# Merge phase: reordered prologue and first two pipeline steps across the DMA, tensor, scalar and vector queues

A Trainium2 kernel in raw Bass, reviewed for correctness before it was run.

## The reference

~~~python
import math
import jax, jax.numpy as jnp
from jax import lax
import numpy as np
D_MODEL = 1024
BATCH = 1
SEQ = 2048
DEPTH = 1
CHUNK = 64
ROPE_THETA = 10000.0
A_HEADS = 8
A_KV_HEADS = 2
A_HEAD_DIM = 64
A_WINDOW = 128
A_WINDOW_CHUNKS = A_WINDOW // CHUNK
B_HEADS = 4
B_HEAD_DIM = 64
B_V_DIM = 2 * B_HEAD_DIM
Q_BLOCK = 128
N_GROUPS = 4
EXPERTS_PER_GROUP = 8
N_EXPERTS = N_GROUPS * EXPERTS_PER_GROUP
TOP_K = 2
EXPERT_FF = 512
ALPHA = (2.0 * DEPTH) ** 0.25
BETA = (8.0 * DEPTH) ** -0.25
LN_EPS = 1e-5
RMS_EPS = 1e-5
NEG_INF = -1e30
A_Q_W = A_HEADS * A_HEAD_DIM
A_KV_W = A_KV_HEADS * A_HEAD_DIM
B_QK_W = B_HEADS * 2 * B_HEAD_DIM
B_V_W = B_HEADS * B_V_DIM
GATE_W = 2 * D_MODEL
IN_SIZES = [A_Q_W, A_KV_W, A_KV_W, B_QK_W, B_QK_W, B_V_W, GATE_W]
IN_W = sum(IN_SIZES)
IN_SPLITS = [int(v) for v in np.cumsum(IN_SIZES[:-1])]
kernel_name = 'hybrid_swa_sink_diffattn_hmoe_deepnorm'
def layer_norm(x, g, b):
    xf = x.astype(jnp.float32)
    mu = jnp.mean(xf, -1, keepdims=True)
    var = jnp.mean(jnp.square(xf - mu), -1, keepdims=True)
    y = (xf - mu) * lax.rsqrt(var + LN_EPS) * g.astype(jnp.float32) + b.astype(jnp.float32)
    return y.astype(x.dtype)
def rope_tables(positions, dim):
    inv = 1.0 / (ROPE_THETA ** (jnp.arange(0, dim, 2, dtype=jnp.float32) / dim))
    ang = positions.astype(jnp.float32)[..., None] * inv
    return jnp.cos(ang)[:, :, None, :], jnp.sin(ang)[:, :, None, :]
def apply_rope(x, cos, sin):
    xf = x.astype(jnp.float32)
    x1, x2 = jnp.split(xf, 2, axis=-1)
    return jnp.concatenate([x1 * cos - x2 * sin, x2 * cos + x1 * sin], -1).astype(x.dtype)
def window_chunks(t, n):
    nc = t.shape[1]
    pad = [(0, 0), (0, 0)] + [(0, 0)] * (t.ndim - 2)
    parts = []
    for s in range(n - 1, -1, -1):
        pad[1] = (s, 0)
        parts.append(jnp.pad(t[:, :nc - s], pad))
    return jnp.concatenate(parts, axis=2)
def swa_sink_attention(q, k, v, sinks):
    b, s, _, d = q.shape
    nc = s // CHUNK
    grp = A_HEADS // A_KV_HEADS
    qc = q.reshape(b, nc, CHUNK, A_KV_HEADS, grp, d)
    kb = window_chunks(k.reshape(b, nc, CHUNK, A_KV_HEADS, d), A_WINDOW_CHUNKS)
    vb = window_chunks(v.reshape(b, nc, CHUNK, A_KV_HEADS, d), A_WINDOW_CHUNKS)
    sc = jnp.einsum('bnqkgd,bnjkd->bnkgqj', qc, kb).astype(jnp.float32) * (d ** -0.5)
    shift = A_WINDOW_CHUNKS - 1 - jnp.arange(A_WINDOW_CHUNKS * CHUNK) // CHUNK
    valid = jnp.arange(nc)[:, None] >= shift[None, :]
    sc = jnp.where(valid[None, :, None, None, None, :], sc, NEG_INF)
    sink = sinks.astype(jnp.float32).reshape(1, 1, A_KV_HEADS, grp, 1, 1)
    m = jnp.maximum(jnp.max(sc, -1, keepdims=True), sink)
    e = jnp.exp(sc - m)
    p = e / (jnp.sum(e, -1, keepdims=True) + jnp.exp(sink - m))
    o = jnp.einsum('bnkgqj,bnjkd->bnqkgd', p.astype(v.dtype), vb)
    return o.reshape(b, s, A_HEADS * d)
def diff_attention(q, k, v, lam, subln_g, lambda_init):
    b, s, h, _, d = q.shape
    nb = s // Q_BLOCK
    q_blocks = jnp.moveaxis(q.reshape(b, nb, Q_BLOCK, h, 2, d), 1, 0)
    key_chunk = jnp.arange(s) // CHUNK
    scale = d ** -0.5
    def block(args):
        qb, i = args
        sc = jnp.einsum('bqhmd,bshmd->bhmqs', qb, k).astype(jnp.float32) * scale
        q_chunk = (i * Q_BLOCK + jnp.arange(Q_BLOCK)) // CHUNK
        mask = key_chunk[None, :] <= q_chunk[:, None]
        p = jax.nn.softmax(jnp.where(mask, sc, NEG_INF), axis=-1)
        a = p[:, :, 0] - lam * p[:, :, 1]
        return jnp.einsum('bhqs,bshe->bqhe', a.astype(v.dtype), v)
    o = lax.map(block, (q_blocks, jnp.arange(nb)))
    o = jnp.moveaxis(o, 0, 1).reshape(b, s, h, B_V_DIM)
    of = o.astype(jnp.float32)
    of = of * lax.rsqrt(jnp.mean(jnp.square(of), -1, keepdims=True) + RMS_EPS)
    of = of * subln_g.astype(jnp.float32) * (1.0 - lambda_init)
    return of.astype(v.dtype).reshape(b, s, h * B_V_DIM)
def hierarchical_moe(x, w_group, b_group, w_router, b_router, w_gate_up, w_down):
    b, s, dm = x.shape
    t = b * s
    xt = x.reshape(t, dm)
    glog = (xt @ w_group + b_group).astype(jnp.float32)
    pg = jax.nn.softmax(glog, -1)
    gsel = jnp.argmax(glog, -1)
    pg_sel = jnp.take_along_axis(pg, gsel[:, None], 1)[:, 0]
    elog = (xt @ w_router + b_router).astype(jnp.float32).reshape(t, N_GROUPS, EXPERTS_PER_GROUP)
    elog = jnp.take_along_axis(elog, gsel[:, None, None], 1)[:, 0]
    pe = jax.nn.softmax(elog, -1)
    topv, topi = lax.top_k(pe, TOP_K)
    wts = pg_sel[:, None] * topv / jnp.sum(topv, -1, keepdims=True)
    eid = (gsel[:, None] * EXPERTS_PER_GROUP + topi).reshape(-1)
    order = jnp.argsort(eid)
    tok = order // TOP_K
    sizes = jnp.bincount(eid, length=N_EXPERTS).astype(jnp.int32)
    xs = xt[tok]
    hgu = lax.ragged_dot(xs, w_gate_up, sizes)
    g, u = jnp.split(hgu, 2, axis=-1)
    ys = lax.ragged_dot(jax.nn.silu(g) * u, w_down, sizes)
    ys = ys * wts.reshape(-1)[order][:, None].astype(ys.dtype)
    out = jnp.zeros((t, dm), ys.dtype).at[tok].add(ys)
    return out.reshape(b, s, dm)
def setup_inputs(seed: int = 0) -> dict:
    key = jax.random.key(seed)
    ks = jax.random.split(key, 24)
    L, D = DEPTH, D_MODEL
    f32 = jnp.float32
    nrm = lambda k, shape, std: (jax.random.normal(k, shape, f32) * std)
    x = jax.random.normal(ks[0], (BATCH, SEQ, D), f32)
    offs = jax.random.randint(ks[1], (BATCH, 1), 0, 1024, dtype=jnp.int32)
    positions = (jnp.arange(SEQ, dtype=jnp.int32)[None, :] + offs).astype(jnp.int32)
    return {
        'x': x,
        'positions': positions,
        'w_in': nrm(ks[2], (L, D, IN_W), D ** -0.5),
        'b_gate': nrm(ks[3], (L, GATE_W), 0.02),
        'sinks': nrm(ks[4], (L, A_HEADS), 0.5),
        'lambda_q1': nrm(ks[5], (L, B_HEAD_DIM), 0.1),
        'lambda_k1': nrm(ks[6], (L, B_HEAD_DIM), 0.1),
        'lambda_q2': nrm(ks[7], (L, B_HEAD_DIM), 0.1),
        'lambda_k2': nrm(ks[8], (L, B_HEAD_DIM), 0.1),
        'subln_g': 1.0 + nrm(ks[9], (L, B_V_DIM), 0.02),
        'w_proj_a': nrm(ks[10], (L, A_Q_W, D), BETA * A_Q_W ** -0.5),
        'w_proj_b': nrm(ks[11], (L, B_V_W, D), BETA * B_V_W ** -0.5),
        'w_out': nrm(ks[12], (L, D, D), BETA * D ** -0.5),
        'ln1_g': 1.0 + nrm(ks[13], (L, D), 0.02),
        'ln1_b': nrm(ks[14], (L, D), 0.02),
        'w_group': nrm(ks[15], (L, D, N_GROUPS), D ** -0.5),
        'b_group': nrm(ks[16], (L, N_GROUPS), 0.01),
        'w_router': nrm(ks[17], (L, D, N_EXPERTS), D ** -0.5),
        'b_router': nrm(ks[18], (L, N_EXPERTS), 0.01),
        'w_gate_up': nrm(ks[19], (L, N_EXPERTS, D, 2 * EXPERT_FF), D ** -0.5),
        'w_down': nrm(ks[20], (L, N_EXPERTS, EXPERT_FF, D), BETA * EXPERT_FF ** -0.5),
        'ln2_g': 1.0 + nrm(ks[21], (L, D), 0.02),
        'ln2_b': nrm(ks[22], (L, D), 0.02),
    }
def reference(x, positions, w_in, b_gate, sinks, lambda_q1, lambda_k1, lambda_q2, lambda_k2,
              subln_g, w_proj_a, w_proj_b, w_out, ln1_g, ln1_b, w_group, b_group, w_router,
              b_router, w_gate_up, w_down, ln2_g, ln2_b):
    b, s, _ = x.shape
    cos, sin = rope_tables(positions, A_HEAD_DIM)
    for l in range(DEPTH):
        h = x
        proj = h @ w_in[l]
        aq, ak, av, bq, bk, bv, gpre = jnp.split(proj, IN_SPLITS, axis=-1)
        aq = apply_rope(aq.reshape(b, s, A_HEADS, A_HEAD_DIM), cos, sin)
        ak = apply_rope(ak.reshape(b, s, A_KV_HEADS, A_HEAD_DIM), cos, sin)
        av = av.reshape(b, s, A_KV_HEADS, A_HEAD_DIM)
        oa = swa_sink_attention(aq, ak, av, sinks[l])
        lambda_init = 0.8 - 0.6 * math.exp(-0.3 * l)
        lam = (jnp.exp(jnp.sum(lambda_q1[l].astype(jnp.float32) * lambda_k1[l].astype(jnp.float32)))
               - jnp.exp(jnp.sum(lambda_q2[l].astype(jnp.float32) * lambda_k2[l].astype(jnp.float32)))
               + lambda_init)
        bq = apply_rope(bq.reshape(b, s, 2 * B_HEADS, B_HEAD_DIM), cos, sin).reshape(b, s, B_HEADS, 2, B_HEAD_DIM)
        bk = apply_rope(bk.reshape(b, s, 2 * B_HEADS, B_HEAD_DIM), cos, sin).reshape(b, s, B_HEADS, 2, B_HEAD_DIM)
        bv = bv.reshape(b, s, B_HEADS, B_V_DIM)
        ob = diff_attention(bq, bk, bv, lam, subln_g[l], lambda_init)
        ga, gb = jnp.split(jax.nn.sigmoid(gpre + b_gate[l]), 2, axis=-1)
        mix = (ga * (oa @ w_proj_a[l]) + gb * (ob @ w_proj_b[l])) @ w_out[l]
        x = layer_norm(ALPHA * h + mix, ln1_g[l], ln1_b[l])
        ff = hierarchical_moe(x, w_group[l], b_group[l], w_router[l], b_router[l], w_gate_up[l], w_down[l])
        x = layer_norm(ALPHA * x + ff, ln2_g[l], ln2_b[l])
    return x
_drawn_inputs = setup_inputs
def setup_inputs(seed=0):
    import zlib
    import numpy as np
    out = dict(_drawn_inputs(seed))
    spreads = {}
    factors = {'b_gate': 8.0,
     'sinks': 200.0,
     'lambda_q1': 176.275,
     'lambda_k1': 3.495,
     'lambda_q2': 4.37,
     'lambda_k2': 5.533,
     'subln_g': 20.618,
     'b_group': 22.554,
     'b_router': 15.597,
     'ln2_g': 20.683,
     'ln2_b': 21.381,
     'w_proj_a': 4.61}
    for name, (base, spread) in spreads.items():
        noise = np.random.default_rng([zlib.crc32(name.encode()), seed]).standard_normal(out[name].shape)
        drawn = base * np.exp(spread * noise) if base else spread * noise
        out[name] = __import__('jax').numpy.asarray(drawn.astype(out[name].dtype))
    for name, factor in factors.items():
        out[name] = (out[name] * factor).astype(out[name].dtype)
    return out
~~~

## The kernel before

This version passed the check below.

Parts that the change does not touch are left out, as marked.

~~~python
import math
from contextlib import ExitStack
import numpy as np
import concourse.bass as bass
from concourse import mybir
from concourse.alu_op_type import AluOpType as ALU
F32 = mybir.dt.float32
F32R = mybir.dt.float32r
I32 = mybir.dt.int32
ACT = mybir.ActivationFunctionType
AX = mybir.AxisListType
P = 128
SEQ = 2048
D = 1024
KD = D // P
NT = SEQ // P
CHUNK = 64
HD = 64
HALF = HD // 2
A_HEADS = 8
A_KV = 2
B_HEADS = 4
BV = 128
NG = 4
EPG = 8
NE = NG * EPG
FF = 512
ALPHA = 2.0 ** 0.25
EPS = 1e-5
NEG = -1e30
SCALE = HD ** -0.5
LAM_INIT = 0.8 - 0.6 * math.exp(0.0)
A_Q = A_HEADS * HD
A_K = A_KV * HD
B_QK = B_HEADS * 2 * HD
B_V = B_HEADS * BV
QKV = A_Q + 2 * A_K + 2 * B_QK + B_V
GATE = 2 * D
BANK = 512
GROUPS = [(0, 512, 0), (512, 128, 128), (768, 512, 0), (1280, 512, 0), (1792, 0, 512)]
NPIECE = 2 * B_QK // P
MAXT = (2 * SEQ) // P + NE - 1
class Phase:
# ... lines 44 to 54 left out
    def sb(self, name, shape, dt=F32):
        return self.ctx.enter_context(self.nc.sbuf_tensor(f"{self.name}_{name}", shape, dt))
    def ps(self, name, shape, dt=F32):
        return self.ctx.enter_context(self.nc.psum_tensor(f"{self.name}_{name}", shape, dt))
    def sem(self, name):
        self.used.append(self.nc.alloc_semaphore(f"{self.name}_{name}"))
# ... lines 61 to 65 left out
RAW = 4
RAW0 = 2
O_STORES = 16 * A_KV
# ... lines 69 to 96 left out
def project_phase(nc, x_cols, w_in, positions, inv_freq, sinks, w_hi, w_lo, cos_t, sin_t, nsin_t, ident, xt_hi, xt_lo, qk_hi, qk_lo, v_hi, v_lo, oa,
                  lambdas, chunk0):
    QK = 2
    SLOTS = KD // QK
    GH = A_HEADS // A_KV
    NB = 4
    assert A_KV == 2 and GH == 4 and 2 * CHUNK == P and A_KV * HD == P
    two_pi = 2.0 * math.pi
    PI_IN = 3.1415925
# ... lines 106 to 108 left out
    with Phase(nc, "j") as ph:
# ... lines 110 to 133 left out
        PARTS = [slice(0, 2), slice(2, NT)]
# ... lines 135 to 152 left out
        ROT = [j for j, g in enumerate(GROUPS) if g[1]]
        PG = [0, 1, 2, 0, 1]
        HALVES = range(0, KD // 2), range(KD // 2, KD)
        STAGED0 = {2: 0, 3: B_QK // P}
        STORES = 16 * 4
# ... lines 158 to 282 left out
        def _(pe):
            pe.sem_inc(transposed, 2)
            def group(t, u, j, ks_=range(KD)):
# ... lines 286 to 310 left out
                if ks_[-1] == KD - 1:
                    last.then_inc(product[j], 1)
            def turn(t, r, last_tile):
                n = 4 * t + r
                pe.wait_ge(rotated, n + 3)
# ... lines 316 to 438 left out
        def _(act):
            act.sem_inc(stored, STORES)
            def high_w(j):
                for q in range(SLOTS):
                    ks_, cs, raw = part_of(j, q)
# ... lines 444 to 465 left out
            def high_p(t, g):
                m = 2 * t + g
                act.wait_ge(p_turned, m + 1)
                after(act, pv, m)
                nc.scalar.activation(th[:], pt[1][:], ACT.Copy).then_inc(p_hi, 1)
            def tile(t, i, u, last):
                first = isinstance(t, int) and t == 0
# ... lines 473 to 503 left out
                if first:
# ... lines 505 to 511 left out
                    for q in range(SLOTS):
                        act.wait_ge(w_los[q], len(GROUPS))
                    act.wait_ge(stored, STORES * (t + 1))
                    pieces(2)
# ... lines 516 to 570 left out
        def _(dve):
# ... lines 572 to 574 left out
            def low_x(t, u):
                dve.wait_ge(x_hi, t + 1)
                nc.vector.tensor_tensor(xl[:, u, :], x_in, f(xh[:, u, :]), ALU.subtract).then_inc(x_lo, 1)
            def low_w(j):
                for q in range(SLOTS):
                    ks_, cs, raw = part_of(j, q)
                    dve.wait_ge(w_his, SLOTS * j + q + 1)
                    nc.vector.tensor_tensor(low_of(j, ks_), raw, f(high_of(j, ks_)), ALU.subtract).then_inc(w_los[q], 1)
            steps = [0]
            def link(ins):
# ... lines 585 to 587 left out
            STEPS = 17
# ... lines 589 to 645 left out
            def low_p(t, g):
                dve.wait_ge(p_hi, 2 * t + g + 1)
                nc.vector.tensor_tensor(tl[:], pt[1][:], f(th[:]), ALU.subtract).then_inc(p_lo, 1)
            def result(t, g, last_tile):
                m = 2 * t + g
# ... lines 651 to 654 left out
            def tile(t, i, u, last):
# ... lines 656 to 678 left out
                def low_v(j):
                    _, rot, v = GROUPS[j]
                    dve.wait_ge(v_hi_done, 2 * t + (1 if j == 1 else 2))
                    hi, lo = (own[:, u, 0, :], own[:, u, 1, :]) if j == 1 else (vh, vl)
                    nc.vector.tensor_tensor(lo, pg[PG[j]][:, rot:rot + v], f(hi), ALU.subtract).then_inc(v_lo_done, 1)
                def low(r):
                    dve.wait_ge(qk_hi_done, 4 * t + r + 1)
# ... lines 686 to 693 left out
                    else:
                        nc.vector.tensor_tensor(staged_of(1, r), turned_of(r, last), f(staged_of(0, r)), ALU.subtract).then_inc(qk_lo_done, 1)
                if first:
                    dve.wait_ge(tables, 3)
# ... lines 698 to 777 left out
LEAD = A_Q // P
def diff_attention_phase(nc, w_in, b_gate, xt_hi, xt_lo, gates, ident, qk_hi, qk_lo, v_hi, v_lo, oa, ob, chunk0, lead, a_low, sg, lead_w, subln_g, tail):
    MAPS = 2
    NQ = SEQ // P
    NCH = SEQ // BANK
    AHEAD = 3
    groups = [(i * P + P + BANK - 1) // BANK for i in range(NQ)]
    before = [sum(groups[:i]) for i in range(NQ + 1)]
    GB = before[NQ]
    SB = MAPS * GB
# ... lines 788 to 808 left out
    PASSES = 3 * KD
# ... lines 810 to 818 left out
    ten = [(cols[n] * 0.34 + width(scores_at[n]) * 0.228) / P + 0.12 * len(scores_at[n]) for n in range(GB)]
    def gates_from(first):
        fill = [max(vec[n] * 1.5 - ten[n], 0.3) if n >= first else 0.0 for n in range(GB)]
        done = [sum(fill[:n]) / sum(fill) for n in range(GB + 1)]
# ... lines 823 to 846 left out
    with Phase(nc, "b") as ph:
        chunk_at = [lead[:, n, :].rearrange("p (m n) -> p m n", m=MAPS) for n in range(3 * (NCH - 1))]
        qs, kh, kl = ([own] + chunk_at[n * (NCH - 1):(n + 1) * (NCH - 1)] for n, own in enumerate((chunk0.q, chunk0.kh, chunk0.kl)))
        LEAD_LOAD, LEAD_SPLIT = {before[NQ - 3]: (0, 1), before[NQ - 3] + 4: (2, 3)}, {before[NQ - 3] + n: s for s, n in enumerate((2, 3, 6, 7))}
# ... lines 851 to 889 left out
        def _(sp):
            def part(src, h, piece, c):
                return src[h + piece:h + piece + 1, :, c * BANK:(c + 1) * BANK].rearrange("a (m p) n -> p (a m) n", m=MAPS)
            def load_q(h, c):
                if h:
                    sp.wait_ge(scores, SB * (h - 1) + MAPS * before[4 * c + 4])
                for half, src in ((0, qk_hi), (1, qk_lo)):
                    sp.dma_start(f(qs[c][half * HD:(half + 1) * HD]), part(src, h, 0, c)).then_inc(qk_loaded[c], 16)
            def load_k(h, c):
                if h:
                    sp.wait_ge(scores, SB * (h - 1) + MAPS * (before[NQ - 1] + c) + MAPS)
                for half in range(2):
                    rows = slice(half * HD, (half + 1) * HD)
                    sp.dma_start(f(kh[c][rows]), part(qk_hi, h, B_HEADS, c)).then_inc(qk_loaded[c], 16)
                    sp.dma_start(f(kl[c][rows]), part(qk_lo, h, B_HEADS, c)).then_inc(qk_loaded[c], 16)
            def load_v(h, c):
                if h:
# ... lines 907 to 934 left out
            for h in range(B_HEADS):
                for n in range(GB):
# ... lines 937 to 962 left out
                    if nxt == B_HEADS:
# ... lines 964 to 970 left out
                        if n == GB - 2:
                            sp.wait_ge(lead_lo, LEAD - 1)
                            sp.wait_ge(stored[0], 16 * (NQ // 2 * (B_HEADS - 1) + 1))
                            sp.dma_start(chunk0.rows[:, 0, 0:A_Q].rearrange("p (k n) -> p k n", n=P), oa_turned[:, :, 0:P]).then_inc(lead_o, 16)
                            sp.dma_start(chunk0.rows[:, 0, A_Q:], ob[0:P, :]).then_inc(lead_o, 16)
                    for u in ended_at[h][n]:
                        if u + 2 < NT:
# ... lines 978 to 1016 left out
        def _(pe):
            def scores_of(h, i, g):
# ... lines 1019 to 1023 left out
                for m in range(MAPS):
# ... lines 1025 to 1031 left out
                    last.then_inc(scores, 1)
            def turn(h, i, g):
                n = GB * h + before[i] + g
                pe.wait_ge(combined, n + 1)
# ... lines 1036 to 1096 left out
        def _(act):
# ... lines 1098 to 1103 left out
            def high(h, i, g):
                n, ks = GB * h + before[i] + g, keys(i, g)
                act.wait_ge(turned, n + 1)
                nc.scalar.activation(th[:, n % 2, 0:ks.stop - ks.start], pt[n % 2][:, 0:ks.stop - ks.start], ACT.Copy).then_inc(t_hi, 1)
            def finish(h, i):
                k = NQ * h + i
# ... lines 1110 to 1113 left out
                nc.scalar.activation(parts[:, i % 2].rearrange("p s d -> p (s d)"), po[:], ACT.Copy, scale=inv[:, i % (AHEAD + 1), 0:1]).then_inc(scaled, 1)
            def high_w(h, k):
                if h and k < KD - 1:
                    act.wait_ge(g_w_used, (KD - 1) * (h - 1) + k + 1)
# ... lines 1118 to 1139 left out
            for h in range(B_HEADS):
                for n, (i, g) in enumerate(steps):
# ... lines 1142 to 1160 left out
                    if h == B_HEADS - 1 and n == GB - 1:
                        act.wait_ge(lead_o, 32)
                        nc.scalar.activation(lead[:, 2 * LEAD, 0:A_Q], chunk0.rows[:, 0, 0:A_Q], ACT.Copy).then_inc(a_split, 1)
            finish(B_HEADS - 1, NQ - 1)
            for u in ended_at[B_HEADS - 1][GB - 1]:
# ... lines 1166 to 1169 left out
        def _(dve):
# ... lines 1171 to 1176 left out
            def lambda_of_sums():
                dve.wait_ge(lam_ready, 1)
                nc.vector.tensor_tensor(neg_lam[:], lam_exp[:, 1:2], lam_exp[:, 0:1], ALU.subtract).then_inc(lam_step, 1)
                dve.wait_ge(lam_step, 3)
                nc.vector.tensor_scalar(neg_lam[:], neg_lam[:], -LAM_INIT, None, ALU.add).then_inc(lam_step, 1)
# ... lines 1182 to 1221 left out
            def low(h, i, g):
# ... lines 1223 to 1226 left out
                nc.vector.tensor_tensor(tl[:, n % 2, 0:ks.stop - ks.start], pt[n % 2][:, 0:ks.stop - ks.start],
                                        f(th[:, n % 2, 0:ks.stop - ks.start]), ALU.subtract).then_inc(t_lo, 1)
            def low_w(h, k):
                dve.wait_ge(g_w_hi, KD * h + k + 1)
                nc.vector.tensor_tensor(g_wl[:, k, :], g_raw[:, k % RAW, :], f(g_wh[:, k, :]), ALU.subtract).then_inc(g_w_lo, 1)
            def gate_bias(h, u):
                t = NT * h + u
# ... lines 1234 to 1239 left out
            def low_lead(s):
                dve.wait_ge(lead_hi, s + 1)
                nc.vector.tensor_tensor(lead[:, LEAD + s, :], chunk0.rows[:, s % 2, :], f(lead[:, s, :]), ALU.subtract).then_inc(lead_lo, 1)
            for i in range(AHEAD):
                for g in range(groups[i]):
# ... lines 1245 to 1254 left out
            for h in range(B_HEADS):
                for n, (i, g) in enumerate(steps):
# ... lines 1257 to 1289 left out
                    if h == B_HEADS - 1 and n == GB - 1:
                        dve.wait_ge(a_split, 1)
                        nc.vector.tensor_tensor(a_low[:], chunk0.rows[:, 0, 0:A_Q], f(lead[:, 2 * LEAD, 0:A_Q]), ALU.subtract).then_inc(a_split, 1)
            for u in ended_in[B_HEADS - 1][GB - 1][1]:
                gate_bias(B_HEADS - 1, u)
def merge_phase(nc, ident, chunk0, lead, a_low, sg, tail, w_slices, oa, ob, gates, x, ln_g, ln_b, x1, acc, w_group, b_group, w_router, b_router, lg):
    KA, KB = A_Q // P, B_V // P
    NL = NG + NE
    B = BANK // P
    NBATCH = NT // B
    FROM_DRAM = NT - 2
    oa_turned = oa.rearrange("(k s) d n -> (s d) k n", s=2)
    with Phase(nc, "m") as ph:
# ... lines 1303 to 1345 left out
        RS = len(raw) - 2
# ... lines 1347 to 1356 left out
        plt, pl = psw[0:2 * NL, 0:BANK], psw[:, BANK:BANK + B * NL].rearrange("p (v n) -> p v n", v=B)
        def low_rows(k):
            return a_low[:, k * P:(k + 1) * P] if k < KA else b_low[:, (k - KA) * P:(k - KA + 1) * P]
        def low_mix(k):
            return ml[:, k * P:(k + 1) * P]
        def is_tile(t):
            return not isinstance(t, int) or 0 <= t < NT
        def over_steps(eng, step):
# ... lines 1365 to 1374 left out
        def _(sp):
            def load_o(t, u):
                sp.dma_start(oin[:, u, 0:A_Q].rearrange("p (k n) -> p k n", n=P), oa_turned[:, :, bass.ts(t, P)]).then_inc(oin_in[u], 16)
                sp.dma_start(oin[:, u, A_Q:], ob[bass.ts(t, P), :]).then_inc(oin_in[u], 16)
            def load_g(t, u):
                sp.dma_start(gt[:, u, :], gates[bass.ts(t, P), :]).then_inc(gt_in[u], 16)
            def load_x(t, u):
                sp.dma_start(xin[:, u, :], x[0, bass.ts(t, P), :]).then_inc(xin_in[u], 16)
            def step(t, k, u):
                if is_tile(t + 2):
                    sp.wait_ge(a_lo, t + 1)
                    sp.wait_ge(ab_turned, t + 1)
                    load_o(t + 2, u)
                if is_tile(t - 1) and is_tile(t + 1):
                    sp.wait_ge(gated_b, t)
                    load_g(t + 1, 1 - u)
                if is_tile(t - 2) and is_tile(t):
                    sp.wait_ge(y_done, t - 1)
                    load_x(t, u)
            def load_w(n):
                w, k = w_slices[n]
                if user_before[n] is not None:
                    sp.wait_ge(w_los, user_before[n] - LEAD + 1)
                sp.dma_start(raw[slot_of[n]], w[0, k * P:(k + 1) * P, :]).then_inc(raw_in[slot_of[n]], 16)
            sp.sem_inc(oin_in[0], 32)
            sp.sem_inc(a_hi, 1)
            sp.sem_inc(a_lo, 1)
            load_w(LEAD)
            sp.wait_ge(tail, 32)
            load_w(LEAD + 1)
            load_g(0, 0)
            for n in range(LEAD + 2, KA + KB):
                load_w(n)
            load_o(1, 1)
            for n in range(KA + KB, len(w_slices)):
                load_w(n)
            sp.wait_ge(w_los, len(raw))
            load_g(1, 1)
            step(0, 0, 0)
            sp.wait_ge(w_los, len(later))
            load_x(0, 0)
            with nc.allow_non_contiguous_dma("short rows of the router's weights"):
                sp.dma_start(wr[:, :, 0:NG], w_group[0].rearrange("(k p) n -> p k n", p=P)).then_inc(wr_in, 16)
                sp.dma_start(wr[:, :, NG:], w_router[0].rearrange("(k p) n -> p k n", p=P)).then_inc(wr_in, 16)
            sp.dma_start(br[:, 0:NG], b_group.to_broadcast([P, NG])).then_inc(wr_in, 16)
            sp.dma_start(br[:, NG:], b_router.to_broadcast([P, NE])).then_inc(wr_in, 16)
            step(1, 0, 1)
            load_x(1, 1)
            for src, dst in ((ln_g, gam), (ln_b, bet)):
                sp.dma_start(dst[:], src.to_broadcast([P, D])).then_inc(vec_in, 16)
            later_steps(sp, step)
            def reload(r):
                if r < 2:
                    sp.wait_ge(a_lo, NT - 1 + r)
                    sp.wait_ge(ab_turned, NT - 1 + r)
                elif r < len(land):
                    sp.wait_ge(gated_b, NT - 1 + (r - 2) // 2)
                else:
                    sp.wait_ge(r_turned, r - len(land) + 1)
                sp.wait_ge(stored[r % 2], 32 * (r // 2 + 2))
                sp.dma_start(land[r % len(land)], x1[bass.ts(r, P), :]).then_inc(landed[r % len(land)], 16)
            def store(t):
                if t == NT - 1:
# ... lines 1438 to 1451 left out
        def _(pe):
            def turn(src, done, ks):
                for k in ks:
                    last = nc.tensor.transpose(pt[:, k * P:(k + 1) * P], src[:, k * P:(k + 1) * P], ident[:])
                last.then_inc(done, 1)
            def part(out, hi, lo, ks, w0, first, end, split=False):
                for k in ks:
                    if split and w0 + k >= LEAD:
# ... lines 1460 to 1466 left out
            def product(out, hi, lo, ks, w0, done, split=False):
                part(out, hi, lo, ks, w0, ks[0], ks[-1], split).then_inc(done, 1)
            def turn_row(r):
                buf = turned_in[r % 3]
                if r < FROM_DRAM:
                    pe.wait_ge(landed[r % len(land)], 16 * (r // len(land) + 1))
                    src = land[r % len(land)]
                else:
# ... lines 1475 to 1479 left out
                if r < 2:
                    pe.wait_ge(gated_b if r else gated_a, NT)
                elif r > 2:
                    pe.wait_ge(r_lo, r - 2)
# ... lines 1484 to 1504 left out
                pe.wait_ge(lt_done, i + 1)
                if i:
                    pe.wait_ge(logits, i)
                else:
                    pe.wait_ge(fold_step, 3)
                for v in range(B):
                    last = nc.tensor.matmul(pl[:, v, :], lt[:, i % 2, v * P:(v + 1) * P], fold[:], start=True, stop=True)
                last.then_inc(folded, 1)
            def step(t, k, u):
                first = isinstance(t, int) and t == 0
                if is_tile(t):
                    pe.wait_ge(a_lo, t + 1)
                    if not first:
                        pe.wait_ge(ab_lo, t + 1)
                second = isinstance(t, int) and t == 1
                if is_tile(t - 1) and not second:
                    pe.wait_ge(mixed, t)
                    turn(pa, m_turned, range(KD))
                if is_tile(t):
                    if is_tile(t - 1):
                        pe.wait_ge(gated_a, t)
                    if first:
                        part(psa, abh, low_rows, range(0, KA - 1), 0, 0, KA - 1, True)
                        pe.wait_ge(normed, 1)
                        turn(oin[:, 0, :], ab_turned, range(KA, KD))
                        part(psa, abh, low_rows, range(KA - 1, KA), 0, 0, KA - 1, True).then_inc(a_done, 1)
                        pe.wait_ge(ab_lo, 1)
                    else:
                        product(psa, abh, low_rows, range(0, KA), 0, a_done)
                    if second:
                        pe.wait_ge(mixed, t)
                        turn(pa, m_turned, range(KD))
                    if is_tile(t - 1):
                        pe.wait_ge(gated_b, t)
                    product(psb, abh, low_rows, range(KA, KA + KB), 0, b_done, first)
                if isinstance(t, int) and t == NT:
                    turn_row(0)
                    turn_row(1)
                if is_tile(t - 1):
                    pe.wait_ge(m_lo, t)
                if is_tile(t + 1):
                    pe.wait_ge(normed, t + 2)
                    turn(oin[:, 1 - u, :], ab_turned, range(KA, KD))
                if isinstance(t, int) and t == NT:
                    pe.wait_ge(y_done, t - 1)
                    part(psw, mh, low_mix, range(0, KD // 2), KA + KB, 0, KD - 1)
                    turn_row(2)
                    part(psw, mh, low_mix, range(KD // 2, KD), KA + KB, 0, KD - 1).then_inc(w_done, 1)
                elif is_tile(t - 1):
                    if is_tile(t - 2):
                        pe.wait_ge(y_done, t - 1)
                    product(psw, mh, low_mix, range(KD), KA + KB, w_done, isinstance(t, int) and t == 1)
            over_steps(pe, step)
# ... lines 1558 to 1567 left out
        def _(act):
            for u in range(2):
                act.sem_inc(stored[u], 32)
            def root(t):
                act.wait_ge(squared, t + 1)
                nc.scalar.activation(rt[:], ss[:], ACT.Sqrt, bias=eps[:], scale=1.0 / BV).then_inc(rooted, 1)
            def high_w(n):
                act.wait_ge(raw_in[slot_of[n]], 16 * (use_of[n] + 1))
                nc.scalar.activation(w_hi[n], raw[slot_of[n]], ACT.Copy).then_inc(w_his, 1)
            def high_a(t, k, u):
                act.wait_ge(oin_in[u], 32 * (k + 1))
                act.wait_ge(a_done, t)
                nc.scalar.activation(abh[:, 0:A_Q], oin[:, u, 0:A_Q], ACT.Copy).then_inc(a_hi, 1)
            def high_b(t):
                act.wait_ge(ab_turned, t + 1)
                nc.scalar.activation(abh[:, A_Q:], pt[:, A_Q:], ACT.Copy).then_inc(ab_hi, 1)
            def step(t, k, u):
                if is_tile(t - 1):
                    act.wait_ge(m_turned, t)
                    nc.scalar.activation(mh[:], pt[:], ACT.Copy).then_inc(m_hi, 1)
                if is_tile(t + 1):
                    root(t + 1)
                if isinstance(t, int) and t == 0:
                    for n in range(KA + KB, KA + KB + 4):
                        high_w(n)
                if is_tile(t - 2):
                    act.wait_ge(var_done, t - 1)
                    nc.scalar.activation(sd[:], mv[:, 1:2], ACT.Sqrt, bias=eps_x[:]).then_inc(sd_done, 1)
                if is_tile(t + 1):
                    high_a(t + 1, k + u, 1 - u)
                    high_b(t + 1)
                if isinstance(t, int) and t == 0:
                    for n in range(KA + KB + 4, len(w_slices)):
                        high_w(n)
                if is_tile(t - 2) and not (isinstance(t, int) and t >= NT):
                    act.wait_ge(affine, t - 1)
                    act.dma_start(x1[bass.ts(t - 2, P), :], y[:, u, :]).then_inc(stored[u], 16)
                    act.dma_start(acc[bass.ts(t - 2, P), :], y[:, u, :]).then_inc(stored[u], 16)
                if isinstance(t, int) and t == 1:
                    act.wait_ge(wr_in, 64)
                    nc.scalar.activation(wr_hl[:, :, 0:NL], wr, ACT.Copy).then_inc(wr_split, 1)
                if isinstance(t, int) and t == NT:
                    for r in range(5):
                        high_row(r)
            def high_row(r):
                act.wait_ge(r_turned, r + 1)
                i, at = r // B, slice(r % B * P, (r % B + 1) * P)
                nc.scalar.activation(th[i % 2][:, :, at], turned_in[r % 3][:].rearrange("p (c n) -> p c n", c=KD), ACT.Copy).then_inc(r_hi, 1)
            def copy_logits(i):
                act.wait_ge(r_product, i + 1)
                nc.scalar.activation(lt[:, i % 2, :], plt, ACT.Copy).then_inc(lt_done, 1)
            act.wait_ge(vec_step, 2)
            nc.scalar.activation(sd[:], eps[:], ACT.Sqrt).then_inc(warmed, 1)
            act.wait_ge(warmed, 1)
            root(0)
            high_w(KA)
            high_b(0)
            for n in range(KA + 1, KA + KB):
                high_w(n)
            over_steps(act, step)
            high_row(5)
            copy_logits(0)
            for i in range(1, NBATCH):
                for r in range(B * i + 2, min(B * i + 6, NT)):
                    high_row(r)
                copy_logits(i)
            for u in range(2):
                act.wait_ge(stored[u], 32 * (NT // 2 + 1))
        @block.gpsimd
        def _(pool):
            nc.gpsimd.memset(eps[:], EPS).then_inc(vec_step, 1)
# ... lines 1639 to 1644 left out
            def step(t, k, u):
# ... lines 1646 to 1650 left out
                    nc.gpsimd.tensor_tensor(y[:, u, :], y[:, u, :], bet[:], ALU.add).then_inc(affine, 1)
                if is_tile(t):
                    pool.wait_ge(gated_b, t + 1)
                    nc.gpsimd.tensor_tensor(pa[:], pa[:], pb[:], ALU.add).then_inc(mixed, 1)
            over_steps(pool, step)
        @block.vector
        def _(dve):
            def heads(ap):
                return ap.rearrange("p (h d) -> p h d", h=B_HEADS)
            def low_w(n):
                dve.wait_ge(w_his, n - LEAD + 1)
                nc.vector.tensor_tensor(w_lo[n], raw[slot_of[n]], f(w_hi[n]), ALU.subtract).then_inc(w_los, 1)
            def rms(t, k, u):
                b = oin[:, u, A_Q:]
                dve.wait_ge(oin_in[u], 32 * (k + 1))
                nc.vector.tensor_tensor(pb[:, 0:B_V], b, b, ALU.mult).then_inc(rms_step, 1)
                dve.wait_ge(rms_step, 3 * t + 1)
                nc.vector.reduce_sum(ss[:], heads(pb[:, 0:B_V]), axis=AX.X).then_inc(squared, 1)
                dve.wait_ge(rooted, t + 1)
                nc.vector.reciprocal(ri[:], rt[:]).then_inc(rms_step, 1)
                dve.wait_ge(rms_step, 3 * t + 2)
                nc.vector.tensor_tensor(heads(b), heads(b), ri[:].unsqueeze(2).to_broadcast([P, B_HEADS, BV]), ALU.mult).then_inc(rms_step, 1)
                dve.wait_ge(rms_step, 3 * t + 3)
                nc.vector.tensor_tensor(heads(b), heads(b), sg[:].unsqueeze(1).to_broadcast([P, B_HEADS, BV]), ALU.mult).then_inc(normed, 1)
            def low_a(t, u):
                dve.wait_ge(a_hi, t + 1)
                nc.vector.tensor_tensor(a_low[:], oin[:, u, 0:A_Q], f(abh[:, 0:A_Q]), ALU.subtract).then_inc(a_lo, 1)
            def low_b(t):
                dve.wait_ge(ab_hi, t + 1)
                nc.vector.tensor_tensor(b_low[:], pt[:, A_Q:], f(abh[:, A_Q:]), ALU.subtract).then_inc(ab_lo, 1)
            def norm(t, k, u):
                dve.wait_ge(w_done, t + 1)
                dve.wait_ge(xin_in[u], 16 * (k + 1))
                dve.wait_ge(stored[u], 32 * (k + 1))
                nc.vector.scalar_tensor_tensor(y[:, u, :], psw[:], 0.5 / ALPHA, xin[:, u, :], ALU.mult, ALU.add).then_inc(y_done, 1)
                dve.wait_ge(y_done, t + 1)
                nc.vector.bn_stats(st[:, 0, :], y[:, u, 0:BANK])
# ... lines 1688 to 1696 left out
                if isinstance(t, int) and t == NT - 1:
                    dve.wait_ge(vec_in, 32)
                    nc.vector.scalar_tensor_tensor(y[:, u, :], y[:, u, :], mv[:, 0:1], gam[:], ALU.subtract, ALU.mult).then_inc(centred, 1)
                    dve.wait_ge(centred, NT)
                    nc.vector.scalar_tensor_tensor(y[:, u, :], y[:, u, :], rs[:], bet[:], ALU.mult, ALU.add).then_inc(last_affine, 1)
                else:
                    nc.vector.tensor_scalar(y[:, u, :], y[:, u, :], mv[:, 0:1], rs[:], ALU.subtract, ALU.mult).then_inc(centred, 1)
            def low_row(r):
                dve.wait_ge(r_hi, r + 1)
                i, at = r // B, slice(r % B * P, (r % B + 1) * P)
                nc.vector.tensor_tensor(tl[i % 2][:, :, at], turned_in[r % 3][:].rearrange("p (c n) -> p c n", c=KD),
                                        f(th[i % 2][:, :, at]), ALU.subtract).then_inc(r_lo, 1)
            def read_logits(i):
                dve.wait_ge(folded, i + 1)
                nc.vector.tensor_tensor(lg[:, B * i:B * (i + 1), :], pl, br[:].unsqueeze(1).to_broadcast([P, B, NL]), ALU.add).then_inc(logits, 1)
            def step(t, k, u):
                if is_tile(t - 1):
                    dve.wait_ge(m_hi, t)
                    nc.vector.tensor_tensor(ml[:], pt[:], f(mh[:]), ALU.subtract).then_inc(m_lo, 1)
                if is_tile(t + 1):
                    rms(t + 1, k + u, 1 - u)
                if is_tile(t - 2):
                    norm(t - 2, k - 1, u)
                if is_tile(t):
                    dve.wait_ge(a_done, t + 1)
                    dve.wait_ge(gt_in[u], 16 * (k + 1))
                    nc.vector.scalar_tensor_tensor(pa[:], gt[:, u, 0:D], 1.0, psa[:], ALU.add, ALU.mult).then_inc(gated_a, 1)
                    dve.wait_ge(b_done, t + 1)
                    nc.vector.scalar_tensor_tensor(pb[:], gt[:, u, D:], 1.0, psb[:], ALU.add, ALU.mult).then_inc(gated_b, 1)
                if is_tile(t + 1):
                    low_a(t + 1, 1 - u)
                    low_b(t + 1)
                if isinstance(t, int) and t == 0:
                    for n in range(KA + KB, len(w_slices)):
                        low_w(n)
                if isinstance(t, int) and t == 1:
                    dve.wait_ge(wr_split, 1)
                    nc.vector.tensor_tensor(wr_hl[:, :, NL:], wr, f(wr_hl[:, :, 0:NL]), ALU.subtract).then_inc(wr_split, 1)
                if isinstance(t, int) and t == NT:
                    for r in range(3):
                        low_row(r)
            rms(0, 0, 0)
            low_w(KA)
            low_b(0)
            for n in range(KA + 1, KA + KB):
                low_w(n)
            over_steps(dve, step)
            for r in range(B, B + 2):
                low_row(r)
            for i in range(1, NBATCH):
                for r in range(B * i + 2, min(B * i + 6, NT)):
                    low_row(r)
                read_logits(i - 1)
            read_logits(NBATCH - 1)
def route_phase(nc, lg, bounds, idx, weight, x1_pad, raw, load_raw):
    SLOTS = MAXT + 1
    with Phase(nc, "r") as ph:
        values = ph.sb("values", [P, 2, NT, 3, SLOTS], F32R)
# ... lines 1755 to 1789 left out
        QUARTERS = [(c, slice(n * NT // 2, (n + 1) * NT // 2)) for c in range(2) for n in range(2)]
# ... lines 1791 to 1799 left out
        def _(pool):
# ... lines 1801 to 1833 left out
            pool.wait_ge(split_pair, 1)
            ptt(pair_lo[:], pair[:], f(pair_hi[:]), ALU.subtract).then_inc(split_pair, 1)
        @block.tensor
        def _(pe):
# ... lines 1838 to 1867 left out
        def _(dve):
# ... lines 1869 to 1884 left out
            first_of_best(lg[:, :, 0:NG], gm, gk, gsel, NG)
            tt(gexp[:], lg[:, :, 0:NG], over(gm[:], NG), ALU.subtract).then_inc(exp_in, 1)
            gate4 = gsel[:].unsqueeze(3).to_broadcast([P, NT, NG, EPG])
            link(tt(wide[:], lg[:, :, NG:].rearrange("p t (g e) -> p t g e", g=NG), gate4, ALU.mult))
# ... lines 1889 to 1891 left out
            first_of_best(el2[:], m2, ek, sel2, EPG)
            tt(e2[:], m2[:], m1[:], ALU.subtract).then_inc(exp_in, 1)
            link(tt(either[:], sel1[:], sel2[:], ALU.add))
            link(tt(both[:].rearrange("p (g e) t -> p t g e", g=NG), either[:].unsqueeze(2).to_broadcast([P, NT, NG, EPG]), gate4, ALU.mult))
# ... lines 1896 to 1945 left out
def expert_phase(nc, ident, x1, idx, weight, bounds, raw, load_raw, acc, ln_g, ln_b, out):
    EARLY = 4
    LATE_X = 6
    TURN_AT = 3 * KD // 4
    KF = FF // P
    NS = KD + KF
    PIECES = 2
    HP = FF // PIECES
    HX = D // 2
    with Phase(nc, "e") as ph:
# ... lines 1956 to 1978 left out
        ROWS = NS - 2
# ... lines 1980 to 2025 left out
        def _(pool):
# ... lines 2027 to 2033 left out
            def add_rows(g):
# ... lines 2035 to 2040 left out
                pool.indirect_dma_start(out=acc, out_offset=bass.IndirectOffsetOnAxis(ap=idx_out[:, 0:1], axis=0),
                                        in_=yo[:], in_offset=None, compute_op=ALU.add).then_inc(added, 16)
            def expert(e, first):
                b0, b1 = (0, tiles(pool, e)[1]) if first else tiles(pool, e, least=1)
                pool.wait_ge(x_turned, 2 * b0 + 2)
# ... lines 2046 to 2126 left out
        def _(act):
# ... lines 2128 to 2187 left out
            def spread(t):
                act.wait_ge(averaged, t + 1)
                nc.scalar.activation(junk, row(t), ACT.Square, bias=off[:, t:t + 1],
                                     accum_out=square[:, t:t + 1]).then_inc(squared, 1)
            def root(t):
                act.wait_ge(squared, t + 1)
                nc.scalar.activation(sd[:, t:t + 1], square[:, t:t + 1], ACT.Sqrt, bias=eps[:], scale=1.0 / D).then_inc(sd_done, 1)
# ... lines 2195 to 2204 left out
        def _(dve):
            dve.sem_inc(x_lo, 2)
            def low(e, s):
                dve.wait_ge(w_hi, NS * e + s + 1)
                nc.vector.tensor_tensor(wl[:, slot(e, s), :], raw[:, s:s + 1, :], f(wh[:, slot(e, s), :]), ALU.subtract).then_inc(w_lo, 1)
            def low_x(g, half):
                dve.wait_ge(x_hi, 2 * g + half + 1)
                at = slice(half * HX, (half + 1) * HX)
                nc.vector.tensor_tensor(xl[:, at], px[:, at], f(xh[:, at]), ALU.subtract).then_inc(x_lo, 1)
            def tile(g, early_of=None):
                def multiply(p):
                    dve.wait_ge(silu_done, PIECES * g + p + 1)
                    nc.vector.tensor_tensor(h[:, piece(p)], act_g[:, piece(p)], p_gu[p][:, 1, :], ALU.mult).then_inc(h_done, 1)
                def low_h(p):
                    dve.wait_ge(h_hi, PIECES * g + p + 1)
                    nc.vector.tensor_tensor(hl[:, piece(p)], phh[p][:, 0:HP], f(hh[:, piece(p)]), ALU.subtract).then_inc(h_lo, 1)
                def early(*slices):
                    if early_of is not None:
# ... lines 2223 to 2270 left out
def program(nc, a, out, phases=99):
    def dram(name, shape):
        return nc.dram_tensor(name, shape, F32, kind="Internal").ap()
# ... lines 2274 to 2277 left out
    with ExitStack() as ctx:
        ident = ctx.enter_context(nc.sbuf_tensor("ident", [P, P], F32))
# ... lines 2280 to 2282 left out
        tail = nc.alloc_semaphore("tail")
        lg = ctx.enter_context(nc.sbuf_tensor("lg", [P, NT, NG + NE], F32))
# ... lines 2285 to 2300 left out
        bounds = ctx.enter_context(nc.sbuf_tensor("bounds", [P, NE + 1], I32))
        idx = ctx.enter_context(nc.sbuf_tensor("idx", [P, MAXT + 1], I32))
        weight = ctx.enter_context(nc.sbuf_tensor("weight", [P, MAXT + 1], F32))
# ... lines 2304 to 2315 left out
_INS = ["x", "positions", "w_in", "b_gate", "sinks", "lambda_q1", "lambda_k1", "lambda_q2", "lambda_k2", "subln_g",
        "w_proj_a", "w_proj_b", "w_out", "ln1_g", "ln1_b", "w_group", "b_group", "w_router", "b_router", "w_gate_up",
        "w_down", "ln2_g", "ln2_b"]
def kernel(**inputs):
# ... lines 2320 to 2325 left out
    aps = {name: nc.dram_tensor(name, v.shape, mybir.dt.from_np(v.dtype), kind="ExternalInput").ap()
           for name, v in arrays.items()}
    out = nc.dram_tensor("out", (1, SEQ, D), F32, kind="ExternalOutput").ap()
# ... lines 2329 to 2332 left out
~~~

## The change

The change shortens the start of the merge phase, where tiles 0 and 1 wait on weight loads and weight splitting. Tile 1's attention rows are loaded earlier. Its RMS statistics and high/low split are interleaved with the splits of the `w_proj_b` slices, and its transpose is placed in the middle of its own A product. Tile 0's mixed rows are split between `w_out` slices instead of after all of them, so the tensor engine can reach the output product sooner. Steps from tile 2 on keep their old order.

~~~diff
--- before.py
+++ after.py
@@ -1401,17 +1401,17 @@
             sp.sem_inc(a_lo, 1)
             load_w(LEAD)
             sp.wait_ge(tail, 32)
             load_w(LEAD + 1)
-            load_g(0, 0)
+            load_o(1, 1)
             for n in range(LEAD + 2, KA + KB):
                 load_w(n)
-            load_o(1, 1)
+            load_g(0, 0)
             for n in range(KA + KB, len(w_slices)):
                 load_w(n)
+            step(0, 0, 0)
             sp.wait_ge(w_los, len(raw))
             load_g(1, 1)
-            step(0, 0, 0)
             sp.wait_ge(w_los, len(later))
             load_x(0, 0)
             with nc.allow_non_contiguous_dma("short rows of the router's weights"):
                 sp.dma_start(wr[:, :, 0:NG], w_group[0].rearrange("(k p) n -> p k n", p=P)).then_inc(wr_in, 16)
@@ -1513,11 +1513,11 @@
             def step(t, k, u):
                 first = isinstance(t, int) and t == 0
                 if is_tile(t):
                     pe.wait_ge(a_lo, t + 1)
-                    if not first:
-                        pe.wait_ge(ab_lo, t + 1)
                 second = isinstance(t, int) and t == 1
+                if is_tile(t) and not first and not second:
+                    pe.wait_ge(ab_lo, t + 1)
                 if is_tile(t - 1) and not second:
                     pe.wait_ge(mixed, t)
                     turn(pa, m_turned, range(KD))
                 if is_tile(t):
@@ -1528,11 +1528,17 @@
                         pe.wait_ge(normed, 1)
                         turn(oin[:, 0, :], ab_turned, range(KA, KD))
                         part(psa, abh, low_rows, range(KA - 1, KA), 0, 0, KA - 1, True).then_inc(a_done, 1)
                         pe.wait_ge(ab_lo, 1)
+                    elif second:
+                        part(psa, abh, low_rows, range(0, KA // 2), 0, 0, KA - 1)
+                        pe.wait_ge(normed, 2)
+                        turn(oin[:, 1, :], ab_turned, range(KA, KD))
+                        part(psa, abh, low_rows, range(KA // 2, KA), 0, 0, KA - 1).then_inc(a_done, 1)
                     else:
                         product(psa, abh, low_rows, range(0, KA), 0, a_done)
                     if second:
+                        pe.wait_ge(ab_lo, 2)
                         pe.wait_ge(mixed, t)
                         turn(pa, m_turned, range(KD))
                     if is_tile(t - 1):
                         pe.wait_ge(gated_b, t)
@@ -1541,9 +1547,9 @@
                     turn_row(0)
                     turn_row(1)
                 if is_tile(t - 1):
                     pe.wait_ge(m_lo, t)
-                if is_tile(t + 1):
+                if is_tile(t + 1) and not first:
                     pe.wait_ge(normed, t + 2)
                     turn(oin[:, 1 - u, :], ab_turned, range(KA, KD))
                 if isinstance(t, int) and t == NT:
                     pe.wait_ge(y_done, t - 1)
@@ -1580,26 +1586,33 @@
                 nc.scalar.activation(abh[:, 0:A_Q], oin[:, u, 0:A_Q], ACT.Copy).then_inc(a_hi, 1)
             def high_b(t):
                 act.wait_ge(ab_turned, t + 1)
                 nc.scalar.activation(abh[:, A_Q:], pt[:, A_Q:], ACT.Copy).then_inc(ab_hi, 1)
+            def high_m(t):
+                act.wait_ge(m_turned, t + 1)
+                nc.scalar.activation(mh[:], pt[:], ACT.Copy).then_inc(m_hi, 1)
             def step(t, k, u):
-                if is_tile(t - 1):
-                    act.wait_ge(m_turned, t)
-                    nc.scalar.activation(mh[:], pt[:], ACT.Copy).then_inc(m_hi, 1)
+                first = isinstance(t, int) and t == 0
+                if first:
+                    for n in range(KA + KB, KA + KB + 2):
+                        high_w(n)
+                    high_b(1)
+                    for n in range(KA + KB + 2, KA + KB + 5):
+                        high_w(n)
+                    high_m(0)
+                    for n in range(KA + KB + 5, len(w_slices)):
+                        high_w(n)
+                    return
+                if is_tile(t - 1) and not (isinstance(t, int) and t == 1):
+                    high_m(t - 1)
                 if is_tile(t + 1):
                     root(t + 1)
-                if isinstance(t, int) and t == 0:
-                    for n in range(KA + KB, KA + KB + 4):
-                        high_w(n)
                 if is_tile(t - 2):
                     act.wait_ge(var_done, t - 1)
                     nc.scalar.activation(sd[:], mv[:, 1:2], ACT.Sqrt, bias=eps_x[:]).then_inc(sd_done, 1)
                 if is_tile(t + 1):
                     high_a(t + 1, k + u, 1 - u)
                     high_b(t + 1)
-                if isinstance(t, int) and t == 0:
-                    for n in range(KA + KB + 4, len(w_slices)):
-                        high_w(n)
                 if is_tile(t - 2) and not (isinstance(t, int) and t >= NT):
                     act.wait_ge(affine, t - 1)
                     act.dma_start(x1[bass.ts(t - 2, P), :], y[:, u, :]).then_inc(stored[u], 16)
                     act.dma_start(acc[bass.ts(t - 2, P), :], y[:, u, :]).then_inc(stored[u], 16)
@@ -1620,11 +1633,14 @@
             nc.scalar.activation(sd[:], eps[:], ACT.Sqrt).then_inc(warmed, 1)
             act.wait_ge(warmed, 1)
             root(0)
             high_w(KA)
+            high_w(KA + 1)
             high_b(0)
-            for n in range(KA + 1, KA + KB):
-                high_w(n)
+            root(1)
+            high_w(KA + 2)
+            high_a(1, 0, 1)
+            high_w(KA + 3)
             over_steps(act, step)
             high_row(5)
             copy_logits(0)
             for i in range(1, NBATCH):
@@ -1659,20 +1675,27 @@
                 return ap.rearrange("p (h d) -> p h d", h=B_HEADS)
             def low_w(n):
                 dve.wait_ge(w_his, n - LEAD + 1)
                 nc.vector.tensor_tensor(w_lo[n], raw[slot_of[n]], f(w_hi[n]), ALU.subtract).then_inc(w_los, 1)
-            def rms(t, k, u):
+            def rms_sums(t, k, u):
                 b = oin[:, u, A_Q:]
                 dve.wait_ge(oin_in[u], 32 * (k + 1))
                 nc.vector.tensor_tensor(pb[:, 0:B_V], b, b, ALU.mult).then_inc(rms_step, 1)
                 dve.wait_ge(rms_step, 3 * t + 1)
                 nc.vector.reduce_sum(ss[:], heads(pb[:, 0:B_V]), axis=AX.X).then_inc(squared, 1)
+            def rms_root(t):
                 dve.wait_ge(rooted, t + 1)
                 nc.vector.reciprocal(ri[:], rt[:]).then_inc(rms_step, 1)
+            def rms_scaled(t, u):
+                b = oin[:, u, A_Q:]
                 dve.wait_ge(rms_step, 3 * t + 2)
                 nc.vector.tensor_tensor(heads(b), heads(b), ri[:].unsqueeze(2).to_broadcast([P, B_HEADS, BV]), ALU.mult).then_inc(rms_step, 1)
                 dve.wait_ge(rms_step, 3 * t + 3)
                 nc.vector.tensor_tensor(heads(b), heads(b), sg[:].unsqueeze(1).to_broadcast([P, B_HEADS, BV]), ALU.mult).then_inc(normed, 1)
+            def rms(t, k, u):
+                rms_sums(t, k, u)
+                rms_root(t)
+                rms_scaled(t, u)
             def low_a(t, u):
                 dve.wait_ge(a_hi, t + 1)
                 nc.vector.tensor_tensor(a_low[:], oin[:, u, 0:A_Q], f(abh[:, 0:A_Q]), ALU.subtract).then_inc(a_lo, 1)
             def low_b(t):
@@ -1708,39 +1731,57 @@
                                         f(th[i % 2][:, :, at]), ALU.subtract).then_inc(r_lo, 1)
             def read_logits(i):
                 dve.wait_ge(folded, i + 1)
                 nc.vector.tensor_tensor(lg[:, B * i:B * (i + 1), :], pl, br[:].unsqueeze(1).to_broadcast([P, B, NL]), ALU.add).then_inc(logits, 1)
+            def low_m(t):
+                dve.wait_ge(m_hi, t + 1)
+                nc.vector.tensor_tensor(ml[:], pt[:], f(mh[:]), ALU.subtract).then_inc(m_lo, 1)
+            def gate_a(t, k, u):
+                dve.wait_ge(a_done, t + 1)
+                dve.wait_ge(gt_in[u], 16 * (k + 1))
+                nc.vector.scalar_tensor_tensor(pa[:], gt[:, u, 0:D], 1.0, psa[:], ALU.add, ALU.mult).then_inc(gated_a, 1)
+            def gate_b(t, u):
+                dve.wait_ge(b_done, t + 1)
+                nc.vector.scalar_tensor_tensor(pb[:], gt[:, u, D:], 1.0, psb[:], ALU.add, ALU.mult).then_inc(gated_b, 1)
             def step(t, k, u):
-                if is_tile(t - 1):
-                    dve.wait_ge(m_hi, t)
-                    nc.vector.tensor_tensor(ml[:], pt[:], f(mh[:]), ALU.subtract).then_inc(m_lo, 1)
+                if isinstance(t, int) and t == 0:
+                    gate_a(0, 0, 0)
+                    rms_scaled(1, 1)
+                    gate_b(0, 0)
+                    low_b(1)
+                    for n in range(KA + KB, KA + KB + 3):
+                        low_w(n)
+                    low_m(0)
+                    for n in range(KA + KB + 3, len(w_slices)):
+                        low_w(n)
+                    return
+                if is_tile(t - 1) and not (isinstance(t, int) and t == 1):
+                    low_m(t - 1)
                 if is_tile(t + 1):
                     rms(t + 1, k + u, 1 - u)
                 if is_tile(t - 2):
                     norm(t - 2, k - 1, u)
                 if is_tile(t):
-                    dve.wait_ge(a_done, t + 1)
-                    dve.wait_ge(gt_in[u], 16 * (k + 1))
-                    nc.vector.scalar_tensor_tensor(pa[:], gt[:, u, 0:D], 1.0, psa[:], ALU.add, ALU.mult).then_inc(gated_a, 1)
-                    dve.wait_ge(b_done, t + 1)
-                    nc.vector.scalar_tensor_tensor(pb[:], gt[:, u, D:], 1.0, psb[:], ALU.add, ALU.mult).then_inc(gated_b, 1)
+                    gate_a(t, k, u)
+                    gate_b(t, u)
                 if is_tile(t + 1):
                     low_a(t + 1, 1 - u)
                     low_b(t + 1)
-                if isinstance(t, int) and t == 0:
-                    for n in range(KA + KB, len(w_slices)):
-                        low_w(n)
                 if isinstance(t, int) and t == 1:
                     dve.wait_ge(wr_split, 1)
                     nc.vector.tensor_tensor(wr_hl[:, :, NL:], wr, f(wr_hl[:, :, 0:NL]), ALU.subtract).then_inc(wr_split, 1)
                 if isinstance(t, int) and t == NT:
                     for r in range(3):
                         low_row(r)
             rms(0, 0, 0)
             low_w(KA)
+            rms_sums(1, 0, 1)
             low_b(0)
-            for n in range(KA + 1, KA + KB):
-                low_w(n)
+            low_w(KA + 1)
+            rms_root(1)
+            low_w(KA + 2)
+            low_a(1, 1)
+            low_w(KA + 3)
             over_steps(dve, step)
             for r in range(B, B + 2):
                 low_row(r)
             for i in range(1, NBATCH):
~~~

## The check

The check is the build for the chip, then a run in the instruction-level simulator with its race detector on. The run must end, and the outputs must be finite and agree with the reference within bounds. The ways it can end:

A. it passes
B. a data race: two accesses to the same memory (SBUF, PSUM or DRAM) that nothing orders, a PSUM bank conflict among them
C. a semaphore race: a wait that different increments can meet, or an increment or clear that is not ordered with a wait and can change what the wait sees
D. deadlock or hang: instructions wait on each other for ever, whether the build finds the cycle, the simulator stops, or the run times out
E. NaN or inf turns up in an output or on the way
F. wrong values: finite, but they differ from the reference by more than the check allows
G. a read of memory that was never written or still holds another tile's data, or an access out of bounds
H. the build refuses the kernel: no space, an operand or instruction that the hardware rules do not allow, or a check of the builder such as low-precision accumulation
I. the chip stops the program with an error

## The review, before the run

**RMS scratch (`pb`, `ss`, `rt`, `ri`), now split in three.** `rms_step` gains 3 per tile, so tile 1 gives 4, 5, 6 against waits `3 * t + 1`, `+2`, `+3`.
- `rms_sums(1, 0, 1)` overwrites `pb` and `ss` after `rms(0)` waited `rooted` ≥ 1, so tile 0's reduce and root are finished.
- `root(1)` overwrites `rt` after `squared` ≥ 2. Vector reaches that only after its wait for tile 0's reciprocal.
- `rms_root(1)` overwrites `ri` after the `rms_step` ≥ 3 wait.
- `gate_b(0, 0)` overwrites `pb` after `rooted` ≥ 2, hence after tile 1's reduce.
- `rms(2)` writes `pb` after `low_m(0)`. Its `m_hi` wait implies `m_turned` and `mixed`, so the pool's read is done.

The Trainium skill (VectorE page) warns that program order alone does not protect a same-engine read after write. Every such pair here still has a wait.

**`abh` and `a_low` for tile 1.** `high_a(1, 0, 1)` waits `a_done` ≥ 1, which follows all of tile 0's A matmuls. `low_a(1, 1)` waits `a_hi` ≥ 2. For the B half, `ab_turned` = 2 now comes from step 1, after tile 0's B product in PE order, and `gate_b(0, 0)` puts `low_b(1)` behind `b_done`.

**`pt` (PSUM).** Its sequence is:
- Tile 0's B turn, released by `pe.wait_ge(ab_lo, 1)`.
- Tile 1's B turn, released by the new `pe.wait_ge(ab_lo, 2)`.
- Tile 0's mixed turn, released by `m_lo` ≥ 1.
- Tile 2's B turn.

Each overwrite follows both the scalar and the vector read. The Trainium skill (PSUM page) forbids two engines in one bank and quadrant at once; these waits prevent that for `pt`. `psa` is guarded by `gated_a` ≥ 1 and `psb` by `gated_b` ≥ 1.

**Split A product in step 1.** Slices 0–1 and 2–3 share `first` 0 and `end` KA − 1, so one accumulation group opens and closes. The transposes between them write `pt`. Tile 0 already used this shape.

**Counts.** Scalar splits 4, 5, 6, 7, then 8–9, 10–12, 13–15. Vector splits 4–7, 8–10, 11–15. All twelve run once, in order, so `w_his` and `w_los` keep their meaning. The skipped turn in step 0 and skipped mixed splits in step 1 each run once elsewhere. `ab_turned` goes 1, 2, 3 as `high_b` expects.

**Deadlock.**
- Tile 0's B product needs `w_los` = 4. `low_a(1, 1)` stands before `low_w(KA + 3)` but of the tensor engine it needs only `a_done` ≥ 1, which precedes the B product.
- Step 1's turn needs `normed` ≥ 2. Vector issues `rms_scaled(1, 1)` after `gate_a(0)` and before `gate_b(0)`, so nothing circles back.
- `high_b(1)` stands behind slices 8 and 9. Vector has lowered 4–7 by then, so slot reuse can proceed.
- `high_m(0)` stands behind slice 12, and vector has lowered through slice 10 before `low_m(0)`. Only a reused slot last held by slice 11 could block, and `RS = len(raw) - 2` over several slots makes that implausible.

**DMA order.** `load_o(1, 1)` is still after `tail` ≥ 32. The early `step(0, 0, 0)` waits `ab_turned` ≥ 1, so tile 0's rows are consumed; tile 0's A half was split in the previous phase. `oin_in[0]` is 32 from `sem_inc`, then 64. `load_g(0, 0)` only moves later, and `gate_a` waits `gt_in[0]`.

**Least trusted place.** The `raw` slots are views defined in omitted lines, and `mh` and `ml` are now written while later slices are still being split. The old code helps here: its first `mh` write was not ordered after vector's reads of slices 8–15, yet it passed. So `mh` cannot sit in a slot those slices use, and `ml` very likely does not either. Similarly, `load_g(0, 0)` and `load_o(1, 1)` already overlapped unfinished weight loads.

**Numerics.** The products, their summation order and the splits are unchanged. No new uninitialised read or shape appears.

Chances: A 88%, B 5%, C 1%, D 3%, E 0.5%, F 1%, G 1%, H 0.4%, I 0.1%.

Forecast: A.

## The result

The version passed the check. It also gave the right result on a Trainium2 chip.

## Which parts matter

Each of these was run through the same check:

- the change without its part at lines 1584 to 1601 (from `def step(t, k, u):`) of the kernel before: failed with a data race ("RaceCondition: Single-core race (core 0) / WRITE(m_rt) without proper synchronization with prior op READ(m_rt) which is DVE instruction #1854, but this WRITE is only synchronized with DVE instructions through #1851. / Prior Instruction I-13816 : DVE Reciprocal wait:S[m_rooted]>=2 out=[dt.float32@m_ri_set:[[4, 128], [1, 4]]] in=[dt.float32@m_rt_set:[[4, 128], [1, 4]]]  update:S[m_rms_step]++1")
- the change without its part at lines 1721 to 1742 (from `dve.wait_ge(a_done, t + 1)`) of the kernel before: deadlocked ("DeadlockException: Deadlock detected! / simulate(): machine quiescent with 35 timeline(s) still parked — deadlock: /   core 0 I-12403: parked on SemWait { wait: SyncWait { sync_type: semaphore, id: 156, ant_name: Some("m_w_los"), wait_mode: sem_ge_imm, wait_value: Some(3), wait_reg: None }, receive_overhead_ns: 0 }")

## Why

**The RMS chain of tile 1 now crosses two prologues.** Scalar runs `root(0)`, splits of slices KA and KA + 1, `high_b(0)`, `root(1)`, then the split of KA + 2. Vector runs `rms(0, 0, 0)`, `low_w(KA)`, `rms_sums(1, 0, 1)`, `low_b(0)`, `low_w(KA + 1)`, `rms_root(1)`, `low_w(KA + 2)`. `root(1)` waits `squared` ≥ 2, and the second increment comes from the reduce in `rms_sums(1, 0, 1)`. That reduce stands before every vector wait that needs scalar to get past `root(1)`.

**The vector run shows what that order is worth.** Without lines 1721 to 1742, vector keeps the old prologue, while the new `t == 0` branch stays and contains no `rms_sums`.
- Scalar reaches `root(1)` with `squared` at 1 and parks.
- Vector, at `low_w(KA + 2)`, waits `w_his` ≥ 3. Only scalar's `high_w(KA + 2)` supplies it, and that stands after `root(1)`.
- Vector's next `rms` call is in step 1, behind that wait, so the cycle is closed and `w_los` stays at 2.

The printed wait, `m_w_los` at 3, fits. Whether that instruction is a matmul or a load is not shown.

**`rt` has one write and one read per tile.** `root(1)` may overwrite it because the tile 1 reduce follows vector's `dve.wait_ge(rms_step, 3 * t + 2)` for tile 0, which covers tile 0's reciprocal. `root(2)` waits `squared` ≥ 3, and that reduce follows the `rms_step` ≥ 5 wait.

The scalar run confirms the chain by breaking it. The old step 0 calls `root(t + 1)` again. Its wait, `squared` ≥ 2, is already met, so a second write of `rt` is free to meet the reciprocal that waits `m_rooted` ≥ 2. Counting vector instructions back from #1854: `low_w(KA + 1)` is #1853, `low_b(0)` is #1852 and the reduce is #1851. The tool names #1851 as the last one ordered. The early `return` in scalar's step 0 therefore belongs with the prologue's `root(1)`.

**`pt` in step 1.** Tile 1's B turn now happens inside step 1. A wait on `ab_lo` ≥ 2 at the top of that step would wait for `low_b(1)`, which needs `ab_turned` ≥ 2 from later in the same step. The change excludes it with `not first and not second`.

The wait comes back before `turn(pa, m_turned, range(KD))`, where `mixed` alone would not do. `mixed` follows `gate_b(0, 0)`, which stands before `low_b(1)` in vector's order. Dropping the new wait would leave `pt` overwritten while vector may still read it. Both slips were not run.

**Tile 1's high and low A halves.** `high_a(1, 0, 1)` waits `a_done` ≥ 1, after tile 0's last A matmul. `low_a(1, 1)` waits `a_hi` ≥ 2, with one increment from `sem_inc`.

**Mixed rows between the `w_out` splits.** `high_m(0)` and `low_m(0)` run once each in step 0, and step 1 skips them. The pass closes the question of `mh`, `ml` and the `raw` slots, whose layout is in omitted lines.

**Not settled.** The DMA and tensor parts were not left out separately. No run shows whether `load_o(1, 1)` had to move for correctness. It feeds `rms_sums(1, 0, 1)`, which now stands before `low_w(KA + 1)`, so a slot-bound weight load ahead of it might have blocked. That depends on omitted slot tables.

## On a chip

The version was also right on a Trainium2 chip, so little is left open for these inputs. The Trainium skill's VectorE page says that a same-engine read after write with no semaphore can read stale data on silicon, and its PSUM page says that a collision near the edge of the overlap can corrupt reads without an error. Against both, this kernel rests on the printed `rms_step` waits and on the `ab_lo`, `m_lo`, `gated_a` and `gated_b` waits, and one correct chip run does not prove every timing.

## The review in hindsight

The forecast was right. The step that carries most weight is the RMS section: "`root(1)` overwrites `rt` after `squared` ≥ 2. Vector reaches that only after its wait for tile 0's reciprocal." The scalar run failed on exactly that buffer once a second `root(1)` existed.

There is a real gap. The deadlock list never traces scalar's prologue `root(1)` against vector's prologue `rms_sums(1, 0, 1)`, which is the pair the vector run deadlocks on. The counts paragraph covers the weight splits, `ab_turned` and the turns, but does not count `root(1)`, `squared` and `rooted` per tile. Setting the two prologues side by side would have shown both points.

The review named the `raw` slots with `mh` and `ml` as the least trusted place. That was reasonable with the layout omitted, and the pass closes it.

## What to carry to other kernels

When work moves from a loop step into a prologue, count each moved instruction once per tile on every engine. A copy left behind in the step can find its wait already met, as the second `root(1)` did, and then race with the reader of the first.

When two engines' prologues are interleaved, set them side by side and check that each producer stands before any wait that depends on its consumer's engine getting past that consumer. Changing only one side of such a pair can deadlock, as the run without the vector part did.
